# A change to a kernel

A Trainium2 kernel in raw Bass. Each change is traced through the code before it is run; then its result is given, and at the end why.

## The inputs

From the reference program:

~~~python
D_MODEL = 1024
BATCH = 1
SEQ = 256
DEPTH = 2
D_MIX = D_MODEL
W_GROUP = D_MIX // 4
HEAD_DIM = 64
ROT_DIM = HEAD_DIM // 4
ROPE_THETA = 500000.0
Q_BLOCK = 128
EPS = 1e-6
DSA_HEADS = W_GROUP // HEAD_DIM
IDX_HEADS = 8
IDX_DIM = 32
IDX_ROT = IDX_DIM // 4
DSA_TOPK = 256
NSA_HEADS = W_GROUP // HEAD_DIM
CMP_LEN = 32
CMP_STRIDE = 16
SLC_BLOCK = 64
SLC_TOPN = 16
WINDOW = 512
CONV_WIDTH = 3
POOL_GROUPS = 4
POOL_WINDOWS = (2, 4, 8, 16)
POOL_CH = W_GROUP // POOL_GROUPS
D_IN = sum(w for _, w in IN_SPLITS)
take_rows = jax.vmap(lambda a, i: a[i])
GRID_W = 64
CTX_LEN = 256
D_FF = 2816
GLA_HEADS = 4
GLA_DK = 64
GLA_DV = 128
GLA_QK = GLA_HEADS * GLA_DK
GLA_V = GLA_HEADS * GLA_DV
GLA_RANK = 16
GLA_TAU = 16.0
GLA_CHUNK = 64
MLA_HEADS = 4
MLA_D_NOPE = 128
MLA_D_ROPE = 64
MLA_D_V = 128
MLA_D_CQ = 384
MLA_D_CKV = 128
MLA_SCALE = (MLA_D_NOPE + MLA_D_ROPE) ** -0.5
NA_HEADS = 16
NA_HEAD_DIM = 64
NA_KH = 8
NA_KW = 16
ROPE_BASE = 10000.0
N_EVEN = (DEPTH + 1) // 2
def setup_inputs(seed=0):
    out = dict(first_inputs(seed))
    for name, value in second_inputs(seed + 1).items():
        if name != "x":
            out[name + "_2"] = value
    return out
def setup_inputs(seed=0):
    import zlib
    import numpy as np
    out = dict(_drawn_inputs(seed))
    spreads = {}
    factors = {'pe_cmp': 8.0,
     'gla_wg2_b_2': 2.948,
     'gla_norm_g_2': 8.0,
     'mla_q_norm_g_2': 8.0,
     'mla_kv_norm_g_2': 8.0,
     'na_rpb_2': 5.028}
    for name, (base, spread) in spreads.items():
        noise = np.random.default_rng([zlib.crc32(name.encode()), seed]).standard_normal(out[name].shape)
        drawn = base * np.exp(spread * noise) if base else spread * noise
        out[name] = __import__('jax').numpy.asarray(drawn.astype(out[name].dtype))
    for name, factor in factors.items():
        out[name] = (out[name] * factor).astype(out[name].dtype)
    return out
~~~

## The kernel

This version passes the check below. Parts that the changes do not touch are left out, as marked.

~~~python
from contextlib import ExitStack
import numpy as np
import concourse.bass as bass
from concourse import mybir
F32 = mybir.dt.float32
F32R = mybir.dt.float32r
ALU = mybir.AluOpType
ACT = mybir.ActivationFunctionType
AX = mybir.AxisListType.X
P = 128
D = 1024
KT = D // P
T = 256
DEPTH = 2
EPS = 1e-6
HD = 64
# ... lines 17 to 20 left out
NCMP = (T - 32) // 16 + 1
GC = 64
MLA_SCALE = 192.0 ** -0.5
NEG = -1e30
FLOOR = 1e29
# ... lines 26 to 31 stand in the diff
ADA_N = 36
def layer_plan():
    plan, a = [], 0
# ... lines 35 to 47 stand in the diff
    assert a == ADA_N
    return plan + [("out", k) for k in range(4)], after
PLAN, UNIT_ADA = layer_plan()
def stage_table():
    runs = []
    for l in range(DEPTH):
        runs.append((f"layer{l}", len(PLAN), SLAB))
    for l in range(DEPTH):
        for f in (1, 2):
# ... lines 57 to 63 left out
RUNS = stage_table()
START, SIZE, KIND = {}, [], []
# ... lines 66 to 72 left out
NSLABS = len(SIZE)
WHOLE = ("ada", "cmp")
def splitter(b):
    return None if KIND[b] in WHOLE else "dve"
def before(test):
    return np.concatenate([[0], np.cumsum([test(b) for b in range(NSLABS)])]).tolist()
FIRST_LEN = START["ffi100"]
# ... lines 80 to 85 stand in the diff
        at[name] = (o, n)
        o += n
    return at, o
CONST, CONST_N = columns([("ident", P), ("ones", P), ("permA", P), ("permI", P), ("permM", P), ("pairsum", GROUP)])
C1, C1_N = columns([("ropeA", 2 * T), ("ropeI", 2 * T), ("ropeC", 32), ("tri", T), ("cmpm", 32), ("invc", 2 * T)])
C2, C2_N = columns([("ropeM", 2 * T), ("gmask", 2 * GC), ("reset", 2 * T)])
VEC, VEC_N = columns([("norm", DEPTH * KT), ("fnorm", KT), ("conv", DEPTH * 6), ("pscale", DEPTH * 2), ("pe", DEPTH * 32),
                      ("adab", DEPTH * 72), ("c", 2 * KT), ("bg", 4), ("gnorm", 1), ("qnorm", 3), ("kvnorm", 1)])
SML, SML_N = columns([("poolw", DEPTH * 2 * P), ("wg2", 2 * P)])
class Idx:
    def __init__(self, base, reg=None):
        self.base, self.reg = base, reg
    def __add__(self, n):
# ... lines 99 to 105 stand in the diff
    @property
    def par(self):
        return self.d % 2
    def count(self, per_group, at_zero):
        return at_zero if self.reg is None else self.reg * per_group + at_zero
def build(nc, a):
    ctx = ExitStack()
    sems = {}
    def sig(name):
        if name not in sems:
            sems[name] = ctx.enter_context(nc.semaphore(name))
        return sems[name]
    with ctx:
        base = [(nc.sbuf_base + 63) // 64 * 64]
        limit = nc.sbuf_usable_end
        def fixed(name, shape, dt=F32):
            n = int(np.prod(shape[1:])) * 4
            t = nc.alloc_sbuf_tensor_at(name, shape, dt, offset=base[0])
            base[0] += (n + 31) // 32 * 32
            return t
        raw_at = base[0]
# ... lines 127 to 135 stand in the diff
        mod = fixed("mod", [P, DEPTH, 9, KT, 2])
        tiny = fixed("tiny", [P, 144])
        tiny2 = fixed("tiny2", [P, T])
# ... lines 139 to 152 left out
        def vcol(name, i, n=1):
            o, _ = VEC[name]
            return vec[:, o + i:o + i + n]
# ... lines 156 to 161 stand in the diff
        consts_in, acts_in = sig("consts_in"), sig("acts_in")
        out_stored = sig("out_stored")
        dve_step, act_step = sig("dve_step"), sig("act_step")
        b1 = phase([("CZ", [P, KT, 64]), ("TR", [P, 512]), ("c1", [P, C1_N]), ("MIX", [P, 8, T]), ("SM", [P, 2, 4, T]),
                    ("QK", [P, 7, T]), ("QI", [P, 3, T]), ("PT", [P, 2, 2, 512]), ("AB", [P, P + T]), ("CC", [P, 2, T]), ("CX", [P, 2, T]), ("CB", [P, 2, T]),
                    ("DU", [P, 2, 16 + T]), ("SG", [P, 8, T]), ("VT", [P, 2, T]), ("VW", [P, 2, 148]),
                    ("KC", [P, 2, 16]), ("VC", [16, P]), ("UP", [P, 2, 2 + T]), ("W2", [P, 2, 16 + T])])
# ... lines 169 to 184 left out
        def runs_of(eng, name, step):
            s0, n = START[name], dict((r[0], r[1]) for r in RUNS)[name]
# ... lines 187 to 193 left out
        def width(i, after):
            turns = 1
            if i.reg is not None:
                turns = next(turns_of(name) for name, n, _ in RUNS if START[name] <= i.base < START[name] + n)
            return max([SIZE[n] for n in range(i.base + after, i.base + after + 4 * turns, 4) if n < NSLABS], default=0)
        def high(i):
            return wh[:, i.slot if i.base < FIRST_LEN else i.base % 2, :]
# ... lines 201 to 207 stand in the diff
        def split_lo(eng, i, n, who="dve"):
            eng.wait_ge(hi_done, i.count(4, HI[i.base] + 1))
# ... lines 210 to 218 stand in the diff
                split_hi(act, i + n, width(i, n))
        def dve_ahead(dve, i):
            n = next_split(i)
            if n and splitter(i.base + n) == "dve":
                split_lo(dve, i + n, width(i, n))
        def wait_split(pe, i):
            who = splitter(i.base)
            pe.wait_ge(lo_done[who], i.count(4, LO[who][i.base] + 1))
        def slab_begin(pe, i):
            wait_split(pe, i)
            if i.d >= 2:
                pe.wait_ge(drained[i.par], i.count(2, i.d // 2))
        def product(pe, out, i, tiles, rows=slice(0, P), ready=None):
            hi, rest_ = high(i), low(i)
# ... lines 233 to 239 left out
        def dense(pe, i, chunks, kts, xhi, xlo, c0, c1_, ready=None):
# ... lines 241 to 245 left out
            m.then_inc(slab_used, 1)
        def token_major(pe, i, ntok, n, xhi, xlo, kts, krow=0):
# ... lines 248 to 254 left out
            m.then_inc(slab_used, 1)
        def dense_one(pe, i, chunks=2, ready=None):
# ... lines 257 to 260 left out
            m.then_inc(slab_used, 1)
        def bank(i):
            return PS[:, i.par, :].rearrange("p (c t) -> p c t", c=2)
# ... lines 264 to 268 left out
            def after(self, ins):
                self.n += 1
                ins.then_inc(self.sem, 1)
                self.eng.wait_ge(self.sem, self.n)
# ... lines 273 to 284 left out
        def bc(ap, n):
            return ap.unsqueeze(1).broadcast_to([ap.shape[0], n, ap.shape[1]])
        def bl(ap, n):
            return ap.unsqueeze(len(ap.shape)).broadcast_to(list(ap.shape) + [n])
        UNITS = [("S", 0), ("W", 0), ("C", 0), ("A", 0), ("S", 1), ("W", 1), ("C", 1), ("A", 1)]
        UN = len(UNITS)
# ... lines 291 to 298 stand in the diff
            return NCMP if kind == "C" else P * (blk + 1)
        names = """xl_written mix_rest x_chunk v_done cz_zero tr_ready mod_cols mod_read late_in ctx_in kc_raw conv_done
                    sq_ready rms_in rms_out xm_written perms_done roped blk_ready idx_scores_out idx_relu idx_used scores_out
                    soft_max exp_done p_ready pt_ready pt_copied pv_done o_taken pool_in pool_out var_ready root_done mixh_done
                    mixl_done gates_e kc_ready rms_sum sc_ready mod_final xm_hi xm_lo x_scaled gate_act h_hi h_lo ln_sq ln_in
                    ln_sum z_out z_in z_ln ge_in ge_done kq_ready kd_t kdt_done att_out att_masked u_out s_ready og_out oa_done
                    gq_sum gq_sq mg_hi mg_ready cq_sq cq_sum cq_ready cq_hi cq_lo qk2_ready rm_out c2_in c3_in fmax fsoft fexp
                    fnorm ftr fcopy fpv fhi flo qkv_ready""".split()
        on = {n: sig(n) for n in names}
# ... lines 308 to 319 stand in the diff
                if name.startswith("layer"):
                    for k in range(n):
                        load(Idx(START[name] + k), k)
                else:
                    runs_of(sp, name, load)
            sp.wait_ge(on["x_chunk"], KT * 7)
            sp.dma_start(a["out"], X[:, :, 0:T]).then_inc(out_stored, 16)
            sp.wait_ge(out_stored, 16)
        FFN_STAGES = {0: (0, 1, 0, 2 * T), 2: (0, 2, 6, 2 * T), 3: (1, 1, 0, 2 * T), 5: (1, 2, 6, T)}
# ... lines 329 to 340 left out
        def last_slabs(m):
            if m in (1, 4):
                s0 = START["eout" if m == 1 else "oout"]
                return [(Idx(s0 + n), slice(2 * n, 2 * n + 2)) for n in range(4)]
            s0 = START["ffo{1}{0}1".format(*FFN_STAGES[m])]
# ... lines 346 to 355 left out
        def act_modulate(act, m):
            if m == 0:
                act.wait_ge(on["ctx_in"], 16)
# ... lines 359 to 365 left out
            act.activation(X[:, :, 0:WIDTH[m]], X[:, :, 0:WIDTH[m]], ACT.Copy, scale=ALPHA).then_inc(on["x_scaled"], 1)
        def pool_modulate(pool, m):
            if m == 0:
                pool.wait_ge(on["ctx_in"], 16)
# ... lines 370 to 387 left out
        def last_pair(eng, i):
            for par in range(2):
                last = i.d - (i.d - par) % 2
                eng.wait_ge(drained[par], last // 2 + 1)
        def add_residual(dve, m, l, j, i, k, bank, inc):
# ... lines 393 to 400 left out
            if inc:
                mm.then_inc(drained[i.par], 1)
        def act_squares(act, m, i, chunks):
            n = WIDTH[m]
            act.wait_ge(drained[i.par], i.d // 2 + 1)
            act.activation(SQ[:, chunks, 0:n], X[:, chunks, 0:n], ACT.Square).then_inc(on["ln_sq"], 1)
        def pool_stats(pool, ch, m, slabs):
            n = WIDTH[m]
            for s, (i, chunks) in enumerate(slabs):
                for j, (src, sem, count) in enumerate(((X, drained[i.par], i.d // 2 + 1), (SQ, on["ln_sq"], SQUARES[m] + s + 1))):
                    pool.wait_ge(sem, count)
# ... lines 412 to 424 left out
        def post_norm(dve, ch, m):
# ... lines 426 to 433 left out
            dve.tensor_scalar(var, var, 0.0, EPS, ALU.max, ALU.add).then_inc(on["var_ready"], 1)
# ... lines 435 to 444 left out
        def act_ffn(act, m):
            l, f, j, n = FFN_STAGES[m]
            act_modulate(act, m)
            for half in range(2):
                def gate(i, k):
                    act_ahead(act, i)
                    act.wait_ge(slab_used, i.count(4, i.base + 1))
# ... lines 452 to 468 left out
        def dve_ffn(dve, ch, m):
            l, f, j, n = FFN_STAGES[m]
            dve.wait_ge(on["x_scaled"], m + 1)
            for half in range(2):
                h0 = hidden_before(m, half)
                def hidden(i, k):
# ... lines 475 to 477 left out
                    dve.tensor_tensor(hf, SI[:, i.par, 0:n], PS[:, 2 * i.par + 1, 0:n], ALU.mult)\
                        .then_inc(drained[i.par], 1)
                    dve.wait_ge(drained[i.par], i.count(2, i.d // 2 + 1))
# ... lines 481 to 487 left out
                    dve.tensor_tensor(hl, hf, hh.bitcast(F32), ALU.subtract).then_inc(on["h_lo"], 1)
                runs_of(dve, f"ffi{f}{l}{half}", hidden)
                def down(i, k):
                    dve_ahead(dve, i)
                    dve.wait_ge(slab_used, i.count(4, i.base + 1))
# ... lines 493 to 500 left out
        def pe_attend(pe, units, na, f0, g0, q_ap, k_ap, v_ap, pr, ptm):
# ... lines 502 to 512 left out
            def turn(u):
                k0, k1 = unit_keys(units, u)
                pe.wait_ge(on["fnorm"], f0 + u + 1)
                if u >= 2:
                    pe.wait_ge(on["fcopy"], f0 + u - 1)
                for kt in range((k1 - k0) // P):
                    mm = pe.transpose(PS[:, 2 + u % 2, kt * P:(kt + 1) * P], pr[:, u % 2, kt * P:(kt + 1) * P], ident)
                mm.then_inc(on["ftr"], 1)
# ... lines 521 to 540 left out
        def act_attend(act, units, na, f0, g0, scale, pr, ptm, chunk0):
# ... lines 542 to 549 left out
            def hi(g):
# ... lines 551 to 567 left out
        def dve_attend(dve, ch, units, na, f0, g0, scale, pr, chunk0):
# ... lines 569 to 586 left out
            def lo(g):
# ... lines 588 to 607 left out
        def act_even(act, ch):
# ... lines 609 to 611 left out
            s0 = START["even"]
# ... lines 613 to 663 left out
        def pe_even(pe):
            s0 = START["even"]
            def gate_inputs(d):
                o, _ = SML["wg2"]
# ... lines 668 to 743 left out
            for k in range(4):
                i = Idx(START["ukv"] + k)
                if k < 2:
# ... lines 747 to 749 left out
                    mm.then_inc(slab_used, 1)
# ... lines 751 to 765 left out
        def dve_even(dve, ch):
            s0 = START["even"]
# ... lines 768 to 778 left out
            def gate_sums(d):
# ... lines 780 to 797 left out
                dve.tensor_tensor(g, bl(tot, GC), b, ALU.subtract).then_inc(on["ge_in"], 1)
# ... lines 799 to 807 left out
            for k in range(9):
# ... lines 809 to 822 left out
                dve.wait_ge(slab_used, i.base + 1)
# ... lines 824 to 832 left out
                mm.then_inc(drained[i.par], 1)
# ... lines 834 to 841 left out
            dve.tensor_tensor(CL, CQ[:, :, :], CH.bitcast(F32), ALU.subtract).then_inc(on["cq_lo"], 1)
# ... lines 843 to 888 left out
            for k in range(7):
                i = Idx(START["uq"] + k)
                dve_ahead(dve, i)
                dve.wait_ge(slab_used, i.base + 1)
# ... lines 893 to 901 left out
                mm.then_inc(drained[i.par], 1)
                if k == 0:
                    dve.wait_ge(on["gq_sum"], 1)
                    dve.tensor_scalar(rs, PS[:, 4:8, :], 1.0 / P, EPS, ALU.mult, ALU.add).then_inc(on["var_ready"], 1)
# ... lines 906 to 926 left out
            dve.tensor_tensor(LK[:, 1, 0:T], LK[:, 1, 0:T], rk, ALU.add).then_inc(on["qk2_ready"], 1)
# ... lines 928 to 934 left out
        def dve_out(dve, ch, m, l, name):
            dve.wait_ge(on["x_scaled"], m + 1)
            for k in range(4):
                i = Idx(START[name] + k)
                dve_ahead(dve, i)
                dve.wait_ge(slab_used, i.base + 1)
# ... lines 941 to 969 left out
        def dve_odd(dve, ch):
            for k in range(12):
                i = Idx(START["odd"] + k)
                dve_ahead(dve, i)
                dve.wait_ge(slab_used, i.base + 1)
# ... lines 975 to 981 left out
                mm.then_inc(drained[i.par], 1)
            dve.wait_ge(on["c3_in"], 32)
            rp = od["RPB"][:, :, :, :].rearrange("p h d c -> p (h d) c")
            dve.tensor_tensor(rp, rp, bc(od["nmask"][:, :], 112), ALU.add).then_inc(on["qkv_ready"], 1)
# ... lines 986 to 998 left out
        def _(pool):
            ch = Chain(pool, sig("pool_step"))
            M, W2, DU, UP = b1["MIX"], b1["W2"], b1["DU"], b1["UP"]
# ... lines 1002 to 1009 left out
            for l in range(DEPTH):
                s0 = START[f"layer{l}"]
                sum_squares(l)
# ... lines 1013 to 1051 stand in the diff
                pool_stats(pool, ch, m, last_slabs(m))
        @block.scalar
        def _(act):
            ch = Chain(act, act_step)
            act.dma_start(X[:, :, 0:T], a["x"]).then_inc(acts_in, 16)
            for dst, src in ((const, "const"), (vec, "vec")):
                act.dma_start(dst[:, :], a[src]).then_inc(consts_in, 16)
            def squares(n):
                act.activation(b1["MIX"][:, 2 * n:2 * n + 2, :], X[:, 2 * n:2 * n + 2, 0:T], ACT.Square).then_inc(on["sq_ready"], 1)
# ... lines 1061 to 1068 left out
            def block1(l):
                if l == 0:
                    act.wait_ge(acts_in, 16)
                    for n in range(4):
                        squares(n)
                if l == 0:
                    act.wait_ge(consts_in, 2 * 16)
# ... lines 1076 to 1079 left out
                    for b in range(2):
                        split_hi(act, Idx(b), SIZE[b])
                act_root(act, tiny3[:, :])
                for k in range(KT):
                    act.wait_ge(on["rms_out"], KT * l + k + 1)
# ... lines 1085 to 1091 stand in the diff
                        if g:
                            act.wait_ge(on["mod_cols"], g)
                        act.activation(TR[:, :], PS[:, 7, :], ACT.Copy).then_inc(on["tr_ready"], 1)
# ... lines 1095 to 1108 stand in the diff
                    if k in IDX_AT:
                        blk = IDX_AT.index(k)
                        n = P * (blk + 1)
# ... lines 1112 to 1118 left out
                    if k >= 12:
                        act.wait_ge(slab_used, i.base + 1)
                        act.activation(b1["SG"][:, 2 * (k - 12):2 * (k - 12) + 2, :], bank(i), ACT.Silu)\
                            .then_inc(drained[i.par], 1)
# ... lines 1123 to 1125 left out
                for u in range(UN):
# ... lines 1127 to 1136 left out
                    m.then_inc(on["pt_copied"], 1)
                    if u == 1:
                        act.wait_ge(on["mix_rest"], l + 1)
# ... lines 1140 to 1145 stand in the diff
                    i = Idx(s0 + PLAN.index(("out", k)))
                    act_ahead(act, i)
                    act.wait_ge(drained[i.par], i.d // 2 + 1)
# ... lines 1149 to 1153 left out
        def turn_group(pe, l, g):
            pe.wait_ge(on["tr_ready"], GROUPS * l + g + 1)
            o, _ = CONST["pairsum"]
# ... lines 1157 to 1160 left out
        def ada_slab(pe, l, pos, n):
            i = Idx(START[f"layer{l}"] + pos)
            g, j = n // GROUP, n % GROUP
            if j == 0:
                if g:
                    turn_group(pe, l, g - 1)
# ... lines 1167 to 1178 stand in the diff
        def _(pe):
            pe.wait_ge(consts_in, 2 * 16)
            pe.wait_ge(on["sc_ready"], 1)
            def scores(l, u):
# ... lines 1183 to 1186 left out
                for g in range(4):
# ... lines 1188 to 1190 left out
                    if kind == "C":
                        rhs = b1["KC"][r, 0, 0:NCMP]
                    else:
                        rhs = b1["QK"][r, {"A": 2, "S": 5, "W": 6}[kind], 0:keys_of(u)]
# ... lines 1195 to 1209 stand in the diff
                for tt in range(2):
                    for k in range(KT):
                        for j, (x, w) in enumerate(((xh, high(i)), (xh, low(i)), (xl, high(i)))):
                            m = pe.matmul(PS[:, i.par, tt * 256:tt * 256 + n], x[:, k, tt * P:(tt + 1) * P],
                                          w[:, k * n:(k + 1) * n], start=k == 0 and j == 0, stop=k == KT - 1 and j == 2)
                m.then_inc(slab_used, 1)
            def block1(l):
                pe.wait_ge(on["rms_in"], l + 1)
                pe.matmul(PS[:, 4, 0:T], ones, tiny2[:, :], start=True, stop=True).then_inc(on["rms_sum"], 1)
                s0 = START[f"layer{l}"]
                perm = (cst("permI"), cst("permA"))
                for pos, (kind, k) in enumerate(PLAN[:UNIT_ADA[-1][0][0]]):
                    i = Idx(s0 + pos)
                    if kind == "ada":
# ... lines 1224 to 1230 stand in the diff
                    else:
                        dense_one(pe, i, 1 if k == 7 else 2, None if k else (on["xl_written"], KT * l))
                    if k == 2:
                        for par in range(2):
                            pe.wait_ge(drained[par], (i.d - 2 + par) // 2 + 1)
                        pe.matmul(PS[:, 2, :], perm[0], b1["QI"][:, 0:2, :], start=True, stop=True)
                        pe.matmul(PS[:, 3, 0:T], perm[0], b1["QI"][:, 2, :], start=True, stop=True).then_inc(on["perms_done"], 1)
                    if k == 5:
                        pe.wait_ge(drained[1 - i.par], (i.d - 1) // 2 + 1)
                        pe.wait_ge(drained[i.par], (i.d - 2) // 2 + 1)
# ... lines 1241 to 1255 left out
                    if k == 14:
                        pe.wait_ge(on["kc_raw"], l + 1)
                        pe.matmul(PS[:, 4, 0:NCMP], perm[1], b1["KC"][:, 0, 0:NCMP], start=True, stop=True)
                        pe.transpose(PS[0:16, 4, P:2 * P], b1["KC"][:, 1, :], ident).then_inc(on["perms_done"], 1)
                last_pair(pe, Idx(s0 + PLAN.index(("in", IN_N - 1))))
                pe.wait_ge(on["mod_read"], GROUPS * l + 1)
                pe.wait_ge(on["late_in"], 2 * 16)
                pe.wait_ge(on["pool_in"], l + 1)
                for c in range(2):
                    o, _ = SML["poolw"]
# ... lines 1266 to 1314 left out
        def _(dve):
            ch = Chain(dve, dve_step)
            M, W2, DU = b1["MIX"], b1["W2"], b1["DU"]
# ... lines 1318 to 1385 left out
            def rope(l, j):
# ... lines 1387 to 1394 left out
                dve.tensor_tensor(t[:, :, :], t[:, :, :], rt, ALU.add).then_inc(on["roped"], 1)
# ... lines 1396 to 1401 left out
                ch.after(dve.tensor_tensor(b1["KC"][:, 0, 0:NCMP], b1["KC"][:, 0, 0:NCMP], cs[:, 0:NCMP], ALU.mult))
                ch.after(dve.tensor_tensor(b1["KC"][:, 0, 0:NCMP], b1["KC"][:, 0, 0:NCMP], tiny[:, 128:128 + NCMP], ALU.add))
# ... lines 1404 to 1406 left out
            def block1(l):
                if l:
                    dve.wait_ge(on["mod_final"], l)
                else:
                    dve.wait_ge(acts_in, 16)
                    dve.wait_ge(consts_in, 2 * 16)
# ... lines 1413 to 1422 left out
                s0 = START[f"layer{l}"]
# ... lines 1424 to 1426 left out
                def mod_group(g):
                    dve.wait_ge(on["mod_cols"], GROUPS * l + g + 1)
# ... lines 1429 to 1432 left out
                    src = PS[:, 6 if g == 0 else 7, 0:4 * GROUP].rearrange("p (q c s b) -> p q s c b", q=2, c=2, b=2)
                    for half in range(2):
                        m = dve.tensor_tensor(out[:, half, :, :, :], src[:, half, :, :, :],
# ... lines 1436 to 1449 stand in the diff
                        dve.wait_ge(slab_used, i.base + 1)
                    if k == 0:
                        m = dve.tensor_copy(QI[:, 0:2, :], bank(i))
# ... lines 1453 to 1455 left out
                    elif k in (2, 3, 4):
                        o = {2: 0, 3: 3, 4: 5}[k]
                        m = dve.tensor_copy(QK[:, o:o + 2, :], bank(i))
                    elif k == 5:
                        m = dve.tensor_copy(b1["VT"][:, :, :], bank(i))
# ... lines 1461 to 1467 stand in the diff
                        m = dve.tensor_copy(DU[:, :, 16:16 + T], bank(i))
                    if k < 12:
                        m.then_inc(drained[i.par], 1)
                    if k == 3:
                        if l == 0:
                            dve.wait_ge(on["late_in"], 2 * 16)
                        rope(l, 0)
                    if k == 6:
                        dve.wait_ge(drained[i.par], i.d // 2 + 1)
                        dve.tensor_copy(tiny[:, 64:88].rearrange("p (b g) -> p b g", b=2), b1["VW"][:, :, P + 8:P + 20])\
# ... lines 1478 to 1490 stand in the diff
                    if k == 11:
                        top_rounds(0, 4)
                        top_mask(0)
                    if k == 12:
# ... lines 1495 to 1502 stand in the diff
                        top_rounds(1, 3)
                        top_mask(1)
# ... lines 1505 to 1516 left out
                dve.wait_ge(on["conv_done"], l + 1)
                dve.tensor_tensor(M[:, 4:6, :], M[:, 4:6, :], b1["SG"][:, 4:6, :], ALU.mult).then_inc(on["mix_rest"], 1)
# ... lines 1519 to 1536 left out
                for k in range(4):
                    i = Idx(s0 + PLAN.index(("out", k)))
                    dve_ahead(dve, i)
                    dve.wait_ge(slab_used, i.base + 1)
                    m = dve.tensor_tensor(X[:, 2 * k:2 * k + 2, 0:T], X[:, 2 * k:2 * k + 2, 0:T], bank(i), ALU.add)
                    m.then_inc(drained[i.par], 1)
                for par in range(2):
                    last = i.d - (i.d - par) % 2
                    dve.wait_ge(drained[par], last // 2 + 1)
                mod_group(GROUPS - 1)
                dve.wait_ge(on["mod_read"], GROUPS * (l + 1))
# ... lines 1548 to 1577 left out
def rope_tables(pos_angles, head, rot, interleaved=False):
# ... lines 1579 to 1581 left out
    for p in range(P):
# ... lines 1583 to 1587 left out
        else:
            half = rot // 2
# ... lines 1590 to 1592 left out
def constants():
    t = np.arange(T)
    inv = lambda base, n: (np.float32(base) ** (-np.arange(n, dtype=np.float32) / n)).astype(np.float32)
# ... lines 1596 to 1598 left out
    cc, sc_, _ = rope_tables(ang(np.arange(16) * 16 + 31, inv(500000.0, 8)), 64, 16)
    f = inv(10000.0, 16)
    cm, sm, pm = rope_tables(np.concatenate([ang(t // 64, f), ang(t % 64, f)], 1), 64, 64, True)
# ... lines 1602 to 1610 left out
    invc = np.stack([[1.0 / np.minimum(t + 1, win[p // HD][c]) for c in range(2)] for p in range(P)]).reshape(P, -1)
# ... lines 1612 to 1621 left out
def pack(x, norm_w, w_in, w_out, conv_w, pe_cmp, w_cmp_k, w_cmp_v, pool_w, pool_scale, final_norm_w,
# ... lines 1623 to 1630 left out
    whole = lambda w: np.stack([slab(w, chunk(seq, 2 * n), chunk(seq, 2 * n + 1)) for n in range(4)])
    s = spans(IN_SPLITS)
    dup = lambda n: np.concatenate([s[n], s[n]])
    for l in range(DEPTH):
        w = w_in[l]
        pair = lambda n: slab(w, chunk(s[n]), chunk(s[n], 1))
        va = rows_by_partition(w, np.concatenate([dup("a_v"), dup("b_vs")])).reshape(P, -1)
        g = s["b_g"].reshape(2, 2, 3).transpose(2, 1, 0).reshape(-1)
        tok = lambda w_, c: rows_by_partition(w_, c).reshape(P, -1)
# ... lines 1640 to 1647 stand in the diff
    for l in range(DEPTH):
        for f, wi, wo in ((1, ffn1_w_in_2[l], ffn1_w_out_2[l]), (2, ffn2_w_in_2[l], ffn2_w_out_2[l])):
            for half in range(2):
# ... lines 1651 to 1658 left out
    tok = lambda w_, c: rows_by_partition(w_, c).reshape(P, -1)
# ... lines 1660 to 1664 left out
    kv = np.arange(1024).reshape(4, 256)
# ... lines 1666 to 1701 left out
~~~

## The check

Each version is built for the chip and then run in the instruction-level simulator with its race detector on. The run must end, and the outputs must be finite and agree with the reference within bounds. A version can fail by a data race, a semaphore race, a deadlock, NaN or inf, wrong values, a read of memory that it has not written, or a refusal by the build. The simulator fills memory that was never written with NaN and refuses most reads of bytes that still belong to an earlier tile. The race detector takes semaphore waits and drains, with what follows from them, as order. Queue order serves between TensorE's matmuls and transposes, except in the row-tile case below; on another engine it does not order a compute instruction's write after an earlier compute instruction's read, whatever the distance. It also counts as data races, when nothing orders them, two engines on one PSUM bank and 32-partition quadrant, reads included; two matmuls from different row tiles of one tiling mode into one bank and quadrant; and two Pool instructions in which different Q7 cores both read or both write the same 16 partitions, the cores being counted from each operand's start partition. A wait on an engine's compute instruction covers its earlier compute instructions. Most reads of SBUF or PSUM bytes last written under another tensor's name are refused, padding included.

## Change 1, to the kernel above

~~~diff
--- before.py
+++ after.py
@@ -26,6 +26,7 @@
 TAKEN = -3e38
 SLAB = 2 * KT * P
 RING = 4
+LENT_RING = 3
 IN_N = 16
 IDX_AT = [9, 11]
 GROUP, GROUPS = 12, 3
@@ -35,13 +36,13 @@
     for k in range(IN_N):
         plan.append(("in", k))
         if k == 12:
-            plan += [("cmp", 0), ("cmp", 1)]
-        if k:
+            plan.append(("cmp", 0))
+        for _ in range(0 if k == 0 else 1 if k < 9 else 2):
             plan.append(("ada", a))
             a += 1
     after = {}
     for u in range(-1, 8):
-        n = 3 if u < 2 else 2
+        n = 2 if u < 6 else 0
         after[u] = [(len(plan) + j, a + j) for j in range(n)]
         plan += [("ada", a + j) for j in range(n)]
         a += n
@@ -80,6 +81,8 @@
 BANKED = before(lambda b: KIND[b] not in WHOLE)
 HI = before(lambda b: KIND[b] not in WHOLE)
 LO = {"dve": before(lambda b: splitter(b) == "dve")}
+SPLIT = [b for b in range(NSLABS) if KIND[b] not in WHOLE]
+LENT = [b for b in range(NSLABS) if KIND[b] in WHOLE]
 def columns(parts):
     at, o = {}, 0
     for name, n in parts:
@@ -99,7 +102,13 @@
         return Idx(self.base + n, self.reg)
     @property
     def slot(self):
-        return self.base % RING
+        return BANKED[self.base] % RING
+    @property
+    def turn(self):
+        return BANKED[self.base] // RING
+    @property
+    def lent(self):
+        return self.base - BANKED[self.base]
     @property
     def d(self):
         return BANKED[self.base]
@@ -127,9 +136,12 @@
         raw = fixed("raw", [P, RING, SLAB])
         rest = nc.alloc_sbuf_tensor_at("rest", [P, RING, SLAB], F32R, offset=raw_at)
         wh = fixed("wh", [P, RING, SLAB], F32R)
+        x_at = base[0]
         X = fixed("X", [P, KT, 2 * T])
         xh = fixed("xh", [P, KT, 2 * T], F32R)
         xl = fixed("xl", [P, KT, 2 * T], F32R)
+        lent = [nc.alloc_sbuf_tensor_at(f"lent{n}", [P, KT, 2 * T], F32, offset=x_at + n * KT * 2 * T * 4)[:, :, T:2 * T]
+                for n in range(LENT_RING)]
         const = fixed("const", [P, CONST_N])
         vec = fixed("vec", [P, VEC_N])
         sml = fixed("sml", [P, SML_N])
@@ -156,6 +168,7 @@
         ident, ones = cst("ident"), cst("ones")
         PS = ctx.enter_context(nc.psum_tensor("PS", [P, 8, 512], F32))
         slab_full = [sig(f"slab_full{s}") for s in range(RING)]
+        lent_full = [sig(f"lent_full{s}") for s in range(LENT_RING)]
         hi_done, slab_used = sig("hi_done"), sig("slab_used")
         lo_done = {"dve": sig("lo_done_dve")}
         drained = [sig("drained_even"), sig("drained_odd")]
@@ -201,7 +214,7 @@
         def low(i):
             return rest[:, i.slot, :] if i.base < FIRST_LEN else wh[:, 2 + i.base % 2, :]
         def split_hi(act, i, n):
-            act.wait_ge(slab_full[i.slot], i.count(16, 16 * (i.base // RING + 1)))
+            act.wait_ge(slab_full[i.slot], i.count(16, 16 * (i.turn + 1)))
             if i.base >= FIRST_LEN:
                 act.wait_ge(slab_used, i.count(4, i.base - 1))
             act.activation(high(i)[:, 0:n], raw[:, i.slot, 0:n], ACT.Copy).then_inc(hi_done, 1)
@@ -210,9 +223,9 @@
             eng.tensor_tensor(low(i)[:, 0:n], raw[:, i.slot, 0:n], high(i)[:, 0:n].bitcast(F32),
                               ALU.subtract).then_inc(lo_done[who], 1)
         def next_split(i):
-            if i.base + 2 < FIRST_LEN:
-                return 2 if KIND[i.base + 2] not in WHOLE else 0
-            return 1 if i.base + 1 >= FIRST_LEN and width(i, 1) else 0
+            if i.base < FIRST_LEN - 1:
+                return SPLIT[i.d + 2] - i.base if i.d + 2 < BANKED[FIRST_LEN] else 0
+            return 1 if width(i, 1) else 0
         def act_ahead(act, i):
             n = next_split(i)
             if n:
@@ -291,8 +304,7 @@
         CZ, TR, c1 = b1["CZ"], b1["TR"], b1["c1"]
         SMF = b1["SM"][:, :, :, :].rearrange("p a b c -> p (a b c)")
         CXF = b1["CX"][:, :, :].rearrange("p c t -> p (c t)")
-        BLK = b1["PT"][:, 0, 0, :].rearrange("p (n j) -> p n j", n=16)
-        KCV = b1["PT"][:, 1, 0, 0:T]
+        BLK = b1["PT"][:, 0, 0, :].rearrange("p (v n j) -> p v n j", v=2, n=16)
         ccol = lambda name: cst(name, c1, C1)
         def keys_of(u):
             kind, blk = UNITS[u]
@@ -308,12 +320,19 @@
         block = ctx.enter_context(nc.Block())
         @block.sync
         def _(sp):
+            sp.wait_ge(acts_in, 16)
             for name, n, f in RUNS:
                 def load(i, k, name=name):
+                    if KIND[i.base] in WHOLE:
+                        if i.lent >= LENT_RING:
+                            sp.wait_ge(slab_used, LENT[i.lent - LENT_RING] + 1)
+                        sp.dma_start(lent[i.lent % LENT_RING], a[name][k].rearrange("p (k n) -> p k n", k=KT))\
+                            .then_inc(lent_full[i.lent % LENT_RING], 16)
+                        return
                     if i.base >= RING + FIRST_LEN:
                         sp.wait_ge(lo_done["dve"], i.count(4, LO["dve"][i.base - RING] + 1))
-                    elif i.base >= RING:
-                        sp.wait_ge(slab_used, i.count(4, i.base - RING + 1))
+                    elif i.d >= RING:
+                        sp.wait_ge(slab_used, i.count(4, SPLIT[i.d - RING] + 1))
                     src = a[name][bass.ds(k, 1)].rearrange("a p n -> p (a n)") if i.reg is not None else a[name][k]
                     f = SIZE[i.base]
                     sp.dma_start(raw[:, i.slot, 0:f], src[:, 0:f]).then_inc(slab_full[i.slot], 16)
@@ -1013,39 +1032,35 @@
                 def copied(k):
                     d = BANKED[s0 + PLAN.index(("in", k))]
                     pool.wait_ge(drained[d % 2], d // 2 + 1)
-                for pos, (kind, n) in enumerate(PLAN):
-                    if l == 0 and (kind, n) == ("ada", 7):
-                        pool.wait_ge(consts_in, 2 * 16)
-                        pool.wait_ge(on["late_in"], 2 * 16)
-                    if (kind, n) == ("ada", 9):
-                        copied(8)
-                        copied(9)
-                        ch.after(pool.tensor_tensor(UP[:, :, 2:], b1["CC"][:, :, :], b1["CX"][:, :, :], ALU.mult))
-                        tap = b1["CX"]
-                        for c in range(2):
-                            y = M[:, 4 + c, :]
-                            ch.after(pool.tensor_scalar(y, UP[:, c, 0:T], vcol("conv", l * 6 + c), None, ALU.mult))
-                            for j in (1, 2):
-                                ch.after(pool.tensor_scalar(tap[:, c, :], UP[:, c, j:j + T], vcol("conv", l * 6 + 2 * j + c), None, ALU.mult))
-                                ch.after(pool.tensor_tensor(y, y, tap[:, c, :], ALU.add))
-                    if (kind, n) == ("ada", 10):
-                        copied(10)
-                        ch.after(pool.tensor_tensor(W2[:, :, 1:], DU[:, :, 1:], DU[:, :, 0:15 + T], ALU.add))
-                        pm, inv = b1["CC"], ccol("invc").rearrange("p (c t) -> p c t", c=2)
-                        lo, hi = slice(0, HD), slice(HD, P)
-                        a4 = M[:, 0:3, :].rearrange("p c t -> p (c t)")[:, 0:2 * (T + 16)].rearrange("p (c t) -> p c t", c=2)
-                        a8 = CXF[:, 0:T + 16]
-                        ch.after(pool.tensor_tensor(pm[lo, 0, :], W2[lo, 0, 16:], inv[lo, 0, :], ALU.mult))
-                        ch.after(pool.tensor_tensor(a4[:, :, 3:], W2[:, :, 3:], W2[:, :, 1:14 + T], ALU.add))
-                        ch.after(pool.tensor_tensor(pm[hi, 0, :], a4[hi, 0, 16:], inv[hi, 0, :], ALU.mult))
-                        ch.after(pool.tensor_tensor(a8[:, 7:], a4[:, 1, 7:], a4[:, 1, 3:12 + T], ALU.add))
-                        ch.after(pool.tensor_tensor(pm[lo, 1, :], a8[lo, 16:], inv[lo, 1, :], ALU.mult))
-                        ch.after(pool.tensor_tensor(W2[:, 1, 16:], a8[:, 16:], a8[:, 8:8 + T], ALU.add))
-                        ch.after(pool.tensor_tensor(pm[hi, 1, :], W2[hi, 1, 16:], inv[hi, 1, :], ALU.mult))
-                        pool.tensor_tensor(W2[:, :, 16:], pm[:, :, :], DU[:, :, 16:], ALU.subtract).then_inc(on["pool_in"], 1)
-                    if (kind, n) == ("ada", 13):
-                        copied(11)
-                        pool.tensor_tensor(M[:, 4:6, :], M[:, 4:6, :], b1["CB"][:, :, :], ALU.mult).then_inc(on["conv_done"], 1)
+                if l == 0:
+                    pool.wait_ge(consts_in, 2 * 16)
+                    pool.wait_ge(on["late_in"], 2 * 16)
+                copied(8)
+                copied(9)
+                ch.after(pool.tensor_tensor(UP[:, :, 2:], b1["CC"][:, :, :], b1["CX"][:, :, :], ALU.mult))
+                tap = b1["CX"]
+                for c in range(2):
+                    y = M[:, 4 + c, :]
+                    ch.after(pool.tensor_scalar(y, UP[:, c, 0:T], vcol("conv", l * 6 + c), None, ALU.mult))
+                    for j in (1, 2):
+                        ch.after(pool.tensor_scalar(tap[:, c, :], UP[:, c, j:j + T], vcol("conv", l * 6 + 2 * j + c), None, ALU.mult))
+                        ch.after(pool.tensor_tensor(y, y, tap[:, c, :], ALU.add))
+                copied(10)
+                ch.after(pool.tensor_tensor(W2[:, :, 1:], DU[:, :, 1:], DU[:, :, 0:15 + T], ALU.add))
+                pm, inv = b1["CC"], ccol("invc").rearrange("p (c t) -> p c t", c=2)
+                lo, hi = slice(0, HD), slice(HD, P)
+                a4 = M[:, 0:3, :].rearrange("p c t -> p (c t)")[:, 0:2 * (T + 16)].rearrange("p (c t) -> p c t", c=2)
+                a8 = CXF[:, 0:T + 16]
+                ch.after(pool.tensor_tensor(pm[lo, 0, :], W2[lo, 0, 16:], inv[lo, 0, :], ALU.mult))
+                ch.after(pool.tensor_tensor(a4[:, :, 3:], W2[:, :, 3:], W2[:, :, 1:14 + T], ALU.add))
+                ch.after(pool.tensor_tensor(pm[hi, 0, :], a4[hi, 0, 16:], inv[hi, 0, :], ALU.mult))
+                ch.after(pool.tensor_tensor(a8[:, 7:], a4[:, 1, 7:], a4[:, 1, 3:12 + T], ALU.add))
+                ch.after(pool.tensor_tensor(pm[lo, 1, :], a8[lo, 16:], inv[lo, 1, :], ALU.mult))
+                ch.after(pool.tensor_tensor(W2[:, 1, 16:], a8[:, 16:], a8[:, 8:8 + T], ALU.add))
+                ch.after(pool.tensor_tensor(pm[hi, 1, :], W2[hi, 1, 16:], inv[hi, 1, :], ALU.mult))
+                pool.tensor_tensor(W2[:, :, 16:], pm[:, :, :], DU[:, :, 16:], ALU.subtract).then_inc(on["pool_in"], 1)
+                copied(11)
+                pool.tensor_tensor(M[:, 4:6, :], M[:, 4:6, :], b1["CB"][:, :, :], ALU.mult).then_inc(on["conv_done"], 1)
             sum_squares(2)
             for m in range(6):
                 pool_modulate(pool, m)
@@ -1085,7 +1100,6 @@
                     act.activation(xh[:, k, 0:T], b1["MIX"][:, k, :], ACT.Copy).then_inc(on["xm_written"], 1)
                 s0 = START[f"layer{l}"]
                 def ada_step(pos, a_):
-                    act_ahead(act, Idx(s0 + pos))
                     if a_ % GROUP == GROUP - 1:
                         g = GROUPS * l + a_ // GROUP
                         act.wait_ge(slab_used, s0 + pos + 1)
@@ -1095,14 +1109,13 @@
                 for pos, (kind, k) in enumerate(PLAN[:UNIT_ADA[-1][0][0]]):
                     i = Idx(s0 + pos)
                     if kind != "in":
-                        ada_step(pos, k) if kind == "ada" else act_ahead(act, i)
+                        if kind == "ada":
+                            ada_step(pos, k)
                         continue
                     act_ahead(act, i)
                     if l == 0 and k == 1:
                         act.dma_start(c1[:, :], a["c1"]).then_inc(on["late_in"], 16)
                         act.dma_start(sml[:, :], a["sml"]).then_inc(on["late_in"], 16)
-                    if l == 0 and k == 8:
-                        act.dma_start(X[:, :, T:2 * T], a["ctx"]).then_inc(on["ctx_in"], 16)
                     if k == 7:
                         act.wait_ge(on["gates_e"], 2 * l + 1)
                         act.activation(tiny[:, 64:88], tiny[:, 64:88], ACT.Exp, scale=-1.0).then_inc(on["gates_e"], 1)
@@ -1140,6 +1153,9 @@
                         act.activation(xh[:, 4:8, 0:T], b1["MIX"][:, 4:8, :], ACT.Copy).then_inc(on["mixh_done"], 1)
                     for step in UNIT_ADA[u]:
                         ada_step(*step)
+                if l == DEPTH - 1:
+                    act.wait_ge(slab_used, LENT[-1] + 1)
+                    act.dma_start(X[:, :, T:2 * T], a["ctx"]).then_inc(on["ctx_in"], 16)
                 act.wait_ge(on["o_taken"], 4 * l + 4)
                 act.activation(xh[:, 0:4, 0:T], b1["MIX"][:, 0:4, :], ACT.Copy).then_inc(on["mixh_done"], 1)
                 for k in range(4):
@@ -1167,12 +1183,13 @@
                 if GROUPS * l + g:
                     pe.wait_ge(on["mod_read"], GROUPS * l + g)
             half, row = j // (GROUP // 2), 2 * (j % (GROUP // 2))
-            pe.wait_ge(slab_full[i.slot], 16 * (i.base // RING + 1))
+            slab_ = lent[i.lent % LENT_RING]
+            pe.wait_ge(lent_full[i.lent % LENT_RING], 16 * (i.lent // LENT_RING + 1))
             for e in range(2):
                 for q in range(4):
                     k = 2 * q + e
                     m = pe.matmul(PS[32 * q:32 * q + 32, 7, half * 256:half * 256 + 256], CZ[:, k, 32 - row:64 - row],
-                                  raw[:, i.slot, k * 256:(k + 1) * 256], start=row == 0 and e == 0,
+                                  slab_[:, k, :], start=row == 0 and e == 0,
                                   stop=j % (GROUP // 2) == GROUP // 2 - 1 and e == 1)
             m.then_inc(slab_used, 1)
         @block.tensor
@@ -1195,15 +1212,13 @@
                     o = (h // 2) * T
                     m = pe.matmul(PS[:, 2 + (u % 2) * 2 + h % 2, o:o + keys_of(u)], lhs, rhs, start=True, stop=True)
                 m.then_inc(on["scores_out"], 1)
-            def compress(l, i, s):
+            def compress(l, i):
                 pe.wait_ge(on["idx_relu"], 2 * l + 2)
                 pe.wait_ge(on["blk_ready"], l + 1)
-                pe.wait_ge(slab_full[i.slot], 16 * (i.base // RING + 1))
-                for half in range(2):
-                    r = slice(half * HD, half * HD + HD)
-                    for j in range(16):
-                        m = pe.matmul(PS[:, 2 + half, 0:16], raw[r, i.slot, j * P:(j + 1) * P], BLK[r, :, s * 16 + j],
-                                      start=s == 0 and j == 0, stop=s == 1 and j == 15)
+                pe.wait_ge(lent_full[i.lent % LENT_RING], 16 * (i.lent // LENT_RING + 1))
+                for j in range(16):
+                    m = pe.matmul(PS[:, 2, 0:32], lent[i.lent % LENT_RING][:, j // 2, (j % 2) * P:(j % 2) * P + P],
+                                  BLK[:, :, :, j], start=j == 0, stop=j == 15)
                 m.then_inc(slab_used, 1)
             def token_one(pe, i, n):
                 slab_begin(pe, i)
@@ -1224,7 +1239,7 @@
                         ada_slab(pe, l, pos, k)
                         continue
                     if kind == "cmp":
-                        compress(l, i, k)
+                        compress(l, i)
                         continue
                     if k == 5 or k == 6:
                         token_one(pe, i, 256 if k == 5 else 148)
@@ -1436,14 +1451,14 @@
                                               bl(vec[:, o:o + n].rearrange("p (q s c) -> p q s c", q=2, c=2)[:, half, :, :], 2), ALU.add)
                     m.then_inc(on["mod_read"], 1)
                 def ada_step(pos, a_):
-                    dve_ahead(dve, Idx(s0 + pos))
                     if a_ % GROUP == 0 and a_:
                         mod_group(a_ // GROUP - 1)
                 QI, QK = b1["QI"], b1["QK"]
                 for pos, (kind, k) in enumerate(PLAN[:UNIT_ADA[-1][0][0]]):
                     i = Idx(s0 + pos)
                     if kind != "in":
-                        ada_step(pos, k) if kind == "ada" else dve_ahead(dve, i)
+                        if kind == "ada":
+                            ada_step(pos, k)
                         continue
                     dve_ahead(dve, i)
                     if k < 12:
@@ -1461,7 +1476,13 @@
                     elif k == 6:
                         m = dve.tensor_copy(b1["VW"][:, :, :], bank(i)[:, :, 0:148])
                     elif k == 7:
-                        m = dve.tensor_copy(KCV, bank(i)[:, 0, :])
+                        o = VEC["pe"][0] + 32 * l
+                        for kv in range(2):
+                            r = slice(kv * HD, kv * HD + HD)
+                            for late in range(2):
+                                tok = bank(i)[r, 0, 16 * late:16 * late + 240].rearrange("p (n j) -> p n j", j=16)
+                                m = dve.tensor_tensor(BLK[late * HD:late * HD + HD, kv, 0:NCMP, :], tok,
+                                                      bc(vec[r, o + 16 * late:o + 16 * late + 16], NCMP), ALU.add)
                     elif k in (8, 9, 11):
                         m = dve.tensor_copy(b1[{8: "CC", 9: "CX", 11: "CB"}[k]][:, :, :], bank(i))
                     elif k == 10:
@@ -1478,13 +1499,7 @@
                             .then_inc(on["gates_e"], 1)
                         rope(l, 1)
                     if k == 7:
-                        dve.wait_ge(drained[i.par], i.d // 2 + 1)
-                        o = VEC["pe"][0] + 32 * l
-                        for half in range(2):
-                            kv = KCV[:, 16 * half:16 * half + 240].rearrange("p (n j) -> p n j", j=16)
-                            m = dve.tensor_tensor(BLK[:, 0:NCMP, 16 * half:16 * half + 16], kv,
-                                                  bc(vec[:, o + 16 * half:o + 16 * half + 16], NCMP), ALU.add)
-                        dve.memset(BLK[:, NCMP:16, :], 0.0).then_inc(on["blk_ready"], 1)
+                        dve.memset(BLK[:, :, NCMP:16, :], 0.0).then_inc(on["blk_ready"], 1)
                     if k == 10:
                         top_sum(l, 0)
                         top_rounds(0, 4)
@@ -1495,8 +1510,12 @@
                         top_sum(l, 1)
                         top_rounds(1, 2)
                     if k == 13:
-                        dve.wait_ge(slab_used, s0 + PLAN.index(("cmp", 1)) + 1)
-                        dve.tensor_copy(b1["KC"][:, :, :], PS[:, 2:4, 0:16]).then_inc(on["kc_raw"], 1)
+                        dve.wait_ge(slab_used, s0 + PLAN.index(("cmp", 0)) + 1)
+                        for half in range(2):
+                            r = slice(half * HD, half * HD + HD)
+                            dve.tensor_copy(b1["KC"][r, 0, :], PS[0:HD, 2, 0:16])
+                            m = dve.tensor_copy(b1["KC"][r, 1, :], PS[HD:P, 2, 16:32])
+                        m.then_inc(on["kc_raw"], 1)
                         dve.wait_ge(on["kc_raw"], l + 1)
                         top_rounds(1, 3)
                     if k == 14:
@@ -1640,8 +1659,8 @@
         dense = [pair("a_qi"), slab(w, np.tile(s["a_ki"], 4), dup("a_k")), pair("a_q"), pair("b_q"), slab(w, dup("b_ks"), dup("b_kw")),
                  va, tok(w, np.concatenate([dup("b_vw"), s["a_wi"], g])), slab(w, np.concatenate([s["b_kc"], s["b_vc"]]))]
         dense += [pair(n) for n in ("c_c", "c_x", "d_u", "c_b", "a_gate", "b_gate", "c_gate", "d_gate")]
-        cw = np.concatenate([np.tile(v[l].reshape(32, HD, HD), (1, 1, 2)).transpose(1, 0, 2) for v in (w_cmp_k, w_cmp_v)], 0)
-        slabs = {"in": dense, "cmp": cw.reshape(P, 2, -1).transpose(1, 0, 2), "out": whole(w_out[l]),
+        cw = np.concatenate([v[l].reshape(2, 16, HD, HD).transpose(0, 2, 1, 3).reshape(P, 16, HD) for v in (w_cmp_k, w_cmp_v)], 2)
+        slabs = {"in": dense, "cmp": [cw.reshape(P, -1)], "out": whole(w_out[l]),
                  "ada": [tok(ada_w_2[l], np.arange(n * 256, n * 256 + 256)) for n in range(ADA_N)]}
         out[f"layer{l}"] = np.stack([np.pad(slabs[kind][n], ((0, 0), (0, SLAB - slabs[kind][n].shape[1]))) for kind, n in PLAN])
     cols = np.arange(DFF)
~~~

### Trace

1. The hunks in order.
   - Constants: `LENT_RING = 3`.
   - `layer_plan`: one `cmp` slab instead of two; ada slabs number 0 after in 0, 1 each for k = 1..8, and 2 each for k = 9..15; units get 2 each for u = -1..5 and 0 for u = 6, 7.
   - `SPLIT` and `LENT`: base lists of ring slabs and whole slabs.
   - `Idx`: `slot` and a new `turn` from `BANKED`; a new `lent` ordinal.
   - Allocation: three F32 names `lent0..2` over X, xh, xl, upper halves only. New semaphores `lent_full0..2`.
   - `split_hi` and `next_split`: they count ring slabs, with a look-ahead of two ring slabs.
   - `BLK`: now [P, 2, 16, 16] in PT; `KCV` removed.
   - SP: waits `acts_in`; whole slabs go to lent buffers behind a `slab_used` wait.
   - Pool: same work, no longer keyed to plan positions.
   - ACT and DVE: `ada_step` no longer splits ahead; the ctx DMA moves to after the last lent slab.
   - PE: `ada_slab` and `compress` read lent buffers; compress writes bank 2, 32 columns.
   - DVE: k == 7 builds BLK from PSUM; k == 13 spreads KC into both halves.
   - `pack`: cmp weights relaid.

2. Plan counts. In-slabs carry 8·1 + 7·2 = 22 ada, and units carry 7·2 = 14; the sum is 36, so `assert a == ADA_N` holds. By k: 1..8 give ada 0..7; k = 9 gives 8, 9; k = 10 gives 10, 11; k = 11 gives 12, 13; k = 12 gives cmp, 14, 15; k = 13 gives 16, 17. The layer-0 order near the middle is in 11, ada 12, ada 13, in 12, cmp, ada 14, ada 15, in 13. `UNIT_ADA[-1][0][0]` still exists, because u = -1 has two entries.

3. Lent memory. Each of X, xh, xl takes 8·512·4 = 16384 bytes, a multiple of 32, so `x_at + n * KT * 2 * T * 4` falls on each tensor's start. Lent views cover columns T:2T; layer code visible here uses 0:T. The DMA source `rearrange("p (k n) -> p k n", k=KT)` is 8 × 256 = 2048 = SLAB, and the destination is [128, 8, 256]. Bytes are written and read under the lent name. ctx is written as X only after `slab_used` reaches `LENT[-1] + 1`, so the last lent read is over. Closed.

4. BLK and compress. Is the new tensor_tensor legal? `tok` is the one PSUM input, the pe columns are SBUF, and the output is SBUF; the Trainium skill allows VectorE one PSUM tensor input. Each write covers [64, 15, 16], and the memset covers block 15. The four writes fill both partition halves and both kv. `blk_ready` sits on the memset, the last of them on DVE. The matmul moving operand `BLK[:, :, :, j]` is [128, 2, 16] = 32 columns into `PS[:, 2, 0:32]`. The output rows are partitions 0:64 for kv 0 and 64:128 for kv 1 out of the 128 weight columns; the read takes `PS[0:HD, 2, 0:16]` and `PS[HD:P, 2, 16:32]`, which agrees with the pack's concatenation on the last axis. Partition rows are late·64 + d, matching `reshape(2, 16, HD, HD).transpose(0, 2, 1, 3)`. Closed.

5. Ring accounting. In d uses slot d % 4 and turn d // 4. In 13 has slot 1, turn 3, so `split_hi` waits `slab_full[1] >= 64`, met by the loads of d = 1, 5, 9, 13. The ring load of in 13 waits for slab in 9 to be used. No fault by itself.

6. Can SP, being one in-order queue, reach the slab that ACT and DVE look ahead to? At in d, `act_ahead` splits `SPLIT[i.d + 2]`. First trips: at in 1, SP must reach in 3, passing ada 0 and ada 1 (lent 0 and 1), with no wait. At in 5, SP must pass ada 4 and 5 (lent 4, 5), which wait for ada 1 and 2, used by PE before in 5. With one ada per in this always closes.

7. At in 9, SP must reach in 11, passing ada 8..11. Ada 11 is lent 11 and waits `LENT[8] + 1`, that is, ada 8 used by PE. Ada 8 has j = 8, so the j == 0 branch is skipped; the PE steps between in 9 and ada 8 are partly left out. At in 10, SP must pass ada 10..13; ada 13 (lent 13) waits for ada 10, again with j nonzero. Neither shows a cycle in the printed lines.

8. At in 11, SP must reach in 13, passing ada 12, 13, cmp, 14, 15. The ordinals are 12, 13, 14, 15, 16. Ada 14 is lent 15, so `sp.wait_ge(slab_used, LENT[i.lent - LENT_RING] + 1)` waits for `LENT[12]`, ada 12. Its base is 12 in-slabs plus 12 ada = 24, so the wait is `slab_used >= 25`. Does PE finish ada 12 without anything that ACT or DVE do after their look-ahead at in 11?

9. PE at ada 12: n = 12, g = 1, j = 0. It runs `turn_group(pe, l, 0)`, which waits `tr_ready >= 1`; ACT gave that at ada 11, before in 11. Next come `if GROUPS * l + g:` and `pe.wait_ge(on["mod_read"], GROUPS * l + g)`: with l = 0 this is `mod_read >= 1`.

10. Who raises `mod_read`? Only `mod_group` on DVE, through `m.then_inc(on["mod_read"], 1)`; the layer's closing wait `GROUPS * (l + 1)` agrees with three per layer. `mod_group(0)` is called from `ada_step` when `a_ % GROUP == 0 and a_`, that is at ada 12. In DVE's loop over PLAN, ada 12 comes after in 11, and in 11 begins with `dve_ahead(dve, i)`.

11. `dve_ahead` at in 11: d = 11, `SPLIT[13]` is in 13, kind not whole, so `split_lo` waits `hi_done >= HI[base] + 1 = 14`. ACT produces the fourteenth in `act_ahead` at in 11, where `split_hi` waits `slab_full[1] >= 64`. That needs SP's load of in 13, queued behind the load of ada 14.

12. The loop closes: SP at ada 14 waits for PE to use ada 12; PE waits for DVE's `mod_read`; DVE waits for ACT's split of in 13; ACT waits for SP's load of in 13. Could some earlier increment break it? `slab_used` counts slabs in PE order, so 25 cannot come before ada 12 finishes. `mod_read` starts at 0 in layer 0. No alternative is printed. The old plan put ada 12 after in 13, and DVE's look-ahead was by two plan positions with no three-deep lent wait; the new double ada at k = 11 plus cmp creates the cycle.

13. Remaining places. Pool waits consts and `late_in`, which ACT issues at in 1; then `copied(8)` onward, each supplied by DVE at in 8..11. Pool is not in the cycle. SP's `acts_in` wait is met by ACT's first DMA. The ctx DMA lies later than the stall.

14. Weighing: memory aliasing, shapes and the compress algebra hold as far as printed. The cycle of steps 8 to 12 is made of unconditional waits in layer 0 and does not depend on timing. No earlier race or refusal was found. The forecast is a hang at ada 12 / in 13 of the first layer.

Verdict before the run: it deadlocks (chance of passing: 4 in 100).

### Result

The version deadlocked.

~~~text
DeadlockException: Deadlock detected!
simulate(): machine quiescent with 20 timeline(s) still parked — deadlock:
  core 0 I-1316: parked on SemWait { wait: SyncWait { sync_type: semaphore, id: 111, ant_name: Some("drained_odd"), wait_mode: sem_ge_imm, wait_value: Some(6), wait_reg: None }, receive_overhead_ns: 35 }
  core 0 I-14040: parked on SemWait { wait: SyncWait { sync_type: semaphore, id: 107, ant_name: Some("hi_done"), wait_mode: sem_ge_imm, wait_value: Some(14), wait_reg: None }, receive_overhead_ns: 7 }
  core 0 I-176: parked on SemWait { wait: SyncWait { sync_type: semaphore, id: 108, ant_name: Some("slab_used"), wait_mode: sem_ge_imm, wait_value: Some(25), wait_reg: None }, receive_overhead_ns: 0 }
[cut]
~~~

## Trying a fix

Steps 8 to 12 found it: `slab_used` 25 is SP's wait before ada 14, and `hi_done` 14 is DVE's wait for in 13. Issuing in 13 before ada 14 on SP breaks the loop; sorting a layer's loads by releasing slab supplies that and keeps the denser plan.

~~~diff
--- before.py
+++ after.py
@@ -338,5 +338,10 @@
                     sp.dma_start(raw[:, i.slot, 0:f], src[:, 0:f]).then_inc(slab_full[i.slot], 16)
                 if name.startswith("layer"):
-                    for k in range(n):
+                    def release(k, s0=START[name]):
+                        j = Idx(s0 + k)
+                        if KIND[j.base] in WHOLE:
+                            return LENT[j.lent - LENT_RING] if j.lent >= LENT_RING else -1
+                        return SPLIT[j.d - RING] if j.d >= RING else -1
+                    for k in sorted(range(n), key=release):
                         load(Idx(START[name] + k), k)
                 else:
~~~

Loads now wait for ascending `slab_used` counts, so in 13 follows the release of in 9 and precedes ada 14. The same order cures a hidden second cycle: in 14 looks ahead to out 0, formerly behind every unit's ada load. Each slot's own order is unchanged, and both layers' releases ascend across the boundary. The remaining risk is a race or wrong value in the lent buffers, `BLK` or left-out lines that the hang hid. Chance of passing: 77 in 100.

The patched version passed the check.

The run confirms that the patched load order ends with right values and no race in the simulator; it was not run on a chip. It cures the fault: loads are reordered, no wait is loosened, and the denser plan and the two-slab look-ahead stay. The cycle at in 14 and out 0 was never run by itself, so the run does not prove that half of the forecast alone.

## Why change 1 failed

The rule comes from the code: in one in-order load queue, a load must not stand behind another whose release depends on that load's own arrival. Before the change every slab shared one ring, and load b waited for slab b - 4, so plan order was release order. Two rings, each counting only its own slabs, broke that.

The out slabs fall under the same rule: ada 35, ahead of out 0, waits for ada 32, used in unit 4, after the look-ahead at in 14.

A chip would hang as well: the Trainium skill's page on debugging hangs lists unsatisfiable semaphore waits as a cause.

The trace in hindsight. The forecast of a hang was right, and by the real cause. Step 8 decided it, and steps 9 to 11 closed the loop.

Step 13 is false where it says of Pool's waits "each supplied by DVE at in 8..11". DVE stalls in `dve_ahead` at in 11 before its copy, so `copied(11)`, which waits for `drained_odd` 6, never returns. Step 13 also passed over the second cycle, at in 14 and out 0, which the patched version's sort covers too.

Step 7 leaned on left-out PE lines; the printed waits place the stall later, at ada 12. The counts of step 8 hold: ada 12 at base 24, ada 14 at lent ordinal 15. So does the 64 on `slab_full[1]` in step 5.

To carry over. When one in-order load queue feeds more than one reuse ring, list every load queued ahead of a looked-ahead slab, and check that its reuse wait can be met without anything that comes after the wait for that slab. Issuing loads in the order of their releases keeps this true here. Repeat the check for the last slabs, not only for the first cycle found.
